# A change to a kernel

A Trainium2 kernel in Tile. Each change is traced through the code before it is run; then its result is given, and at the end why.

## The inputs

From the reference program:

~~~python
D_MODEL = 1024
BATCH = 1
SEQ = 1024
DEPTH = 1
HEAD_DIM = 64
N_Q_HEADS = 8
N_KV_HEADS = 2
Q_REP = N_Q_HEADS // N_KV_HEADS
ATTN_WIDTH = N_Q_HEADS * HEAD_DIM
KV_WIDTH = N_KV_HEADS * HEAD_DIM
WINDOW = 128
ATTN_BLOCK = 128
N_GMLP_GROUPS = 8
GMLP_WIDTH = D_MODEL - ATTN_WIDTH
GMLP_GROUP_DIM = GMLP_WIDTH // N_GMLP_GROUPS
CHUNK = 128
MIX_WIDTH = ATTN_WIDTH + GMLP_WIDTH
IN_WIDTH = ATTN_WIDTH + 2 * KV_WIDTH + 2 * GMLP_WIDTH
N_EXPERTS = 32
TOP_K = 4
D_FF = D_MODEL
SWIGLU_LIMIT = 7.0
SWIGLU_ALPHA = 1.702
MOE_BLOCK = 128
LN_EPS = 1e-5
DEEPNORM_ALPHA = (2.0 * DEPTH) ** 0.25
DEEPNORM_BETA = (8.0 * DEPTH) ** -0.25
NEG_INF = -1e30
kernel_name = "hybrid_swa_sink_gmlp_moe_deepnorm"
~~~

The reference program's inputs, by name, type and shape:

~~~text
x: float32 [1, 1024, 1024]
w_in: float32 [1, 1024, 1792]
b_in: float32 [1, 1792]
sinks: float32 [1, 8]
ln_v_g: float32 [1, 512]
ln_v_b: float32 [1, 512]
w_spatial: float32 [1, 8, 128, 128]
b_spatial: float32 [1, 8, 128]
w_out: float32 [1, 1024, 1024]
b_out: float32 [1, 1024]
ln1_g: float32 [1, 1024]
ln1_b: float32 [1, 1024]
w_router: float32 [1, 1024, 32]
b_router: float32 [1, 32]
w_gate: float32 [1, 32, 1024, 1024]
b_gate: float32 [1, 32, 1024]
w_up: float32 [1, 32, 1024, 1024]
b_up: float32 [1, 32, 1024]
w_down: float32 [1, 32, 1024, 1024]
b_down: float32 [1, 32, 1024]
ln2_g: float32 [1, 1024]
ln2_b: float32 [1, 1024]
~~~

## The kernel

This version passes the check below. Parts that the changes do not touch are left out, as marked.

~~~python
import math
from contextlib import ExitStack
import concourse.bass as bass
import concourse.tile as tile
from concourse import mybir
from concourse._compat import with_exitstack
F32 = mybir.dt.float32
F32R = mybir.dt.float32r
F16 = mybir.dt.float16
I32 = mybir.dt.int32
AF = mybir.ActivationFunctionType
OP = mybir.AluOpType
AX = mybir.AxisListType
PSUM = bass.MemoryType.PSUM
DRAM = bass.MemoryType.DRAM
S, D, NB = 1024, 1024, 8
ALPHA = 2.0 ** 0.25
EPS = 1e-5
NEG = -1e30
SENT = -3.0e38
BIG = 3.0e38
NE = 32
LIMIT = 7.0
HS, WS, ZS = 2.0 ** 4, 2.0 ** 10, 2.0 ** 8
G2S = 2.0 ** 11
# ... lines 26 to 34 stand in the diff
CAP = [CAP[r] for r in ORDER]
NFL = NE * 12
class Layer:
    def __init__(self, tc, ctx, a):
        self.tc, self.nc, self.a = tc, tc.nc, a
        self.base = ctx.enter_context(tc.tile_pool(name="base", bufs=1))
        self.dram = ctx.enter_context(tc.tile_pool(name="dram", bufs=1, space=DRAM))
    def consts(self):
        nc, p, a = self.nc, self.base, self.a
        self.iden = p.tile([128, 128], F32, name="iden")
        self.amask = p.tile([128, 2, 128], F32, name="amask")
        ones = self.amask[:, 0]
        nc.gpsimd.memset(ones, 1.0)
        nc.gpsimd.affine_select(self.iden, ones, pattern=[[-1, 128]], compare_op=OP.is_equal, fill=0.0,
                                base=0, channel_multiplier=1)
        self.i4 = p.tile([128, 32], F32, name="i4")
        nc.gpsimd.tensor_copy(self.i4, self.iden[:, 0:32])
        for g in range(1, 4):
            nc.gpsimd.tensor_add(self.i4, self.i4, self.iden[:, 32 * g:32 * g + 32])
        self.mhalf = p.tile([128, 8], F32, name="mhalf")
        nc.gpsimd.memset(self.mhalf, -0.5)
        self.iden16 = p.tile([128, 128], F16, name="iden16")
        nc.gpsimd.tensor_copy(self.iden16, self.iden)
        self.ones16 = p.tile([128, 128], F16, name="ones16")
        nc.gpsimd.memset(self.ones16, 1.0)
        self.below = p.tile([128, 128], F16, name="below")
        nc.gpsimd.affine_select(self.below, self.ones16, pattern=[[1, 128]], compare_op=OP.is_gt, fill=0.0,
                                base=0, channel_multiplier=-1)
        self.iota1 = p.tile([128, 256], F16, name="iota1")
        nc.gpsimd.iota(self.iota1, pattern=[[1, 256]], base=1, channel_multiplier=0,
                       allow_small_or_imprecise_dtypes=True)
        self.dummy = p.tile([128, 2], F32, name="dummy")
        nc.gpsimd.iota(self.dummy[:, 0:1], pattern=[[1, 1]], base=S, channel_multiplier=1,
                       allow_small_or_imprecise_dtypes=True)
        nc.gpsimd.tensor_scalar(self.dummy[:, 1:2], self.dummy[:, 0:1], -1.0, None, op0=OP.mult)
        self.tri = p.tile([96, 32], F32, name="tri")
        self.ibd = p.tile([96, 96], F32, name="ibd")
        nc.sync.dma_start(self.ibd, a["slots"])
        for g in range(3):
            gs = slice(32 * g, 32 * g + 32)
            nc.gpsimd.affine_select(self.tri[gs], ones[gs, 0:32], pattern=[[-1, 32]], compare_op=OP.is_gt,
                                    fill=0.0, base=0, channel_multiplier=1)
        nc.gpsimd.memset(self.amask, 0.0)
        nc.gpsimd.affine_select(self.amask[:, 0], self.amask[:, 0], pattern=[[1, 128]], compare_op=OP.is_gt,
                                fill=NEG, base=0, channel_multiplier=-1)
        nc.gpsimd.affine_select(self.amask[:, 1], self.amask[:, 1], pattern=[[-1, 128]], compare_op=OP.is_ge,
                                fill=NEG, base=0, channel_multiplier=1)
        self.ecol = p.tile([32, 1], F16, name="ecol")
        nc.gpsimd.iota(self.ecol, pattern=[[1, 1]], base=0, channel_multiplier=1,
                       allow_small_or_imprecise_dtypes=True)
        self.LG = p.tile([128, NB, 36], F32, name="LG")
        nc.gpsimd.memset(self.LG, SENT)
        self.T8 = p.tile([128, NB, 8], F32, name="T8")
        nc.gpsimd.memset(self.T8, SENT)
        self.M = p.tile([128, NB, NE], F16, name="M")
        self.cum = p.tile([128, NB + 1, NE], F16, name="cum")
        nc.gpsimd.memset(self.cum[:, 0], 0.0)
        self.TS = p.tile([96, NB, 128], F16, name="TS")
        self.FH = p.tile([128, NB], F32, name="FH")
# ... lines 94 to 100 left out
    def mixer(self):
# ... lines 102 to 105 left out
        self.v = keep.tile([128, NB, 128], F32, name="v")
        self.u = keep.tile([128, 4, S], F32, name="u")
        self.g = keep.tile([128, NB, 512], F32, name="g")
        self.stages()
        with ExitStack() as right:
            def pool(n):
                return right.enter_context(tc.tile_pool(name=n, bufs=1, side="right"))
            self.pl = pool("pl")
            with ExitStack() as main:
                self.px, self.pwt = (main.enter_context(tc.tile_pool(name=n, bufs=1, side="right")) for n in ("px", "pwt"))
                raw = ExitStack()
                self.prw = raw.enter_context(tc.tile_pool(name="prw", bufs=1, side="right"))
# ... lines 118 to 120 left out
        self.pb = self.left.enter_context(tc.tile_pool(name="pb", bufs=1))
        self.blocks()
    def project(self, raw):
        tc, nc, a = self.tc, self.nc, self.a
        px, pl, pwt, prw, ps = self.px, self.pl, self.pwt, self.prw, self.ps
        nc.gpsimd.memset(self.kbd[0:64, 1], 0.0)
        nc.gpsimd.memset(self.kbd[64:128, 0], 0.0)
        ORD = ["q0", "q1", "k", "g0", "q2", "g1", "q3", "v", "u0", "u1", "u2", "u3"]
        TCOL = {"q0": 0, "q1": 1, "q2": 2, "q3": 3, "k": 4, "v": 5, "u0": 6, "u1": 7, "u2": 8, "u3": 9}
# ... lines 130 to 137 left out
        def split_w(n):
            t = RW.pop(n)
# ... lines 140 to 146 left out
            W.setdefault(units[n][0], []).append((wh, wl))
# ... lines 148 to 156 left out
        def t_mm(i):
            h = seq[i][0]
            (wh, wl), = W.pop(i)
            pt = ps.tile([128, 512], F32, name="psp", bufs=2)
# ... lines 161 to 165 left out
        def t_out(i, pt):
# ... lines 167 to 171 left out
            elif pc == "k":
                for z in range(2):
                    zs = slice(64 * z, 64 * z + 64)
                    nc.vector.tensor_scalar(self.kbd[zs, z, hs], pt[zs], self.bT[zs, c:c + 1], None, op0=OP.add)
            elif pc == "v":
                vt = pl.tile([128, 4, 128], F32, name="vt", bufs=1)
                nc.scalar.activation(vt.rearrange("p a b -> p (a b)"), pt, AF.Identity, bias=self.bT[:, c:c + 1])
                def back():
                    pv = ps.tile([128, 4, 128], F32, name="pst", bufs=2)
# ... lines 181 to 183 left out
                slots.setdefault(i + 1, []).append(back)
            else:
                nc.scalar.activation(self.u[:, c - 6, hs], pt, AF.Gelu_apprx_tanh, bias=self.bT[:, c:c + 1])
        def m_block(i, t, w):
            h, pc = seq[i]
            b, n = 4 * h + t, int(pc[1])
            pm = ps.tile([128, 512], F32, name="psp", bufs=2)
# ... lines 191 to 202 left out
        def ln1(b):
# ... lines 204 to 207 left out
            nc.vector.tensor_reduce(st[:, 0], g, axis=AX.X, op=OP.add)
            nc.vector.tensor_scalar(st[:, 1], st[:, 0], 1.0 / 64, None, op0=OP.mult)
            nc.vector.tensor_sub(g, g, bc(st[:, 1]))
            nc.scalar.activation(sq, g, AF.Square)
        def ln2(b):
            g, st, sq = LN[b]
            nc.vector.tensor_reduce(st[:, 2], sq, axis=AX.X, op=OP.add)
            nc.vector.tensor_scalar(st[:, 2], st[:, 2], 1.0 / 64, EPS, op0=OP.mult, op1=OP.add)
            nc.gpsimd.tensor_tensor(st[:, 3], st[:, 2], self.mhalf, op=OP.pow)
        def ln3(b):
            g, st, sq = LN.pop(b)
# ... lines 219 to 221 left out
        slots = {}
        def later(i, f, *x):
            slots.setdefault(i, []).append(lambda: f(*x))
        P = len(ORD)
        for h in range(2):
            i0 = P * h + ORD.index("g1") + 1
# ... lines 228 to 257 left out
        for i, (h, pc) in enumerate(seq):
# ... lines 259 to 264 left out
            else:
                w = W.pop(i)
# ... lines 267 to 284 left out
            for f in slots.pop(i, []):
# ... lines 286 to 289 left out
    def small_loads(self, pl):
# ... lines 291 to 300 left out
        for g in range(8):
            nc.gpsimd.affine_select(self.wsT[:, g], self.wsT[:, g], pattern=[[1, 128]], compare_op=OP.is_ge, fill=0.0,
                                    base=0, channel_multiplier=-1)
        nc.gpsimd.dma_start(self.bs, a["bs_rep"])
    def stages(self):
        nc, a, p, ps = self.nc, self.a, self.pk, self.ps
# ... lines 307 to 313 left out
        MX = self.MX = {}
        def blocks(b):
            return [(0, b - 1), (1, b)] if b else [(0, b)]
        def scores_mm(b, c):
            k0 = max(b - 1, 0) * 128
            nk = 256 if b else 128
            pp = PS[b, c] = ps.tile([128, 2, 256], F32, name="psc", bufs=2)
            nc.tensor.matmul(pp[:, :, :nk], self.q[:, c, 128 * b:128 * b + 128], self.kbd[:, :, k0:k0 + nk],
                             start=True, stop=True)
        def scores_max(b, c):
# ... lines 324 to 329 left out
            s, st, pp = P[b], ST[b], PS.pop((b, c))
            for z in range(2):
                i = 2 * c + z
                nc.vector.tensor_tensor_reduce(out=s[:, c, z, :nk], in0=pp[:, z, :nk], in1=m0, scale=0.125,
                                               scalar=self.sink[:, i:i + 1], op0=OP.add, op1=OP.max,
                                               accum_out=st[:, 0, i:i + 1])
        def exps(b):
            nk = 256 if b else 128
            s, st = P[b], ST[b]
            nc.vector.tensor_scalar(st[:, 1], st[:, 0], -1.0, None, op0=OP.mult)
# ... lines 340 to 344 left out
        def weigh(b):
            nk = 256 if b else 128
            s, st = P[b], ST.pop(b)
            nc.vector.tensor_add(st[:, 4], st[:, 3], st[:, 2])
            nc.vector.reciprocal(st[:, 4], st[:, 4])
            for i in range(8):
                nc.vector.tensor_scalar(s[:, i // 2, i % 2, :nk], s[:, i // 2, i % 2, :nk], st[:, 4, i:i + 1], None,
                                        op0=OP.mult)
        def turn(b):
            s = P.pop(b)
            for i, kb in blocks(b):
                for z in range(2):
                    pp = ps.tile([128, 4, 128], F32, name="pst", bufs=2)
# ... lines 358 to 365 left out
        def attend_mm(b):
            mh, ml = mixed(b)
            po = PS[b] = ps.tile([128, 4, 128], F32, name="pso", bufs=2)
            n = len(blocks(b))
            for i, kb in blocks(b):
                for z in range(2):
                    nc.tensor.matmul(po[64 * z:64 * z + 64], self.v[:, kb, 64 * z:64 * z + 64], PT.pop((b, i, z)),
                                     start=(i == 0), stop=(i == n - 1))
            nc.scalar.copy(mh[:, 0:4], po)
        def attend_ml(b):
            mh, ml = MX[b]
            nc.vector.tensor_sub(ml[:, 0:4], PS.pop(b), mh[:, 0:4].bitcast(F32))
        def gate(b):
            mh, ml = mixed(b)
            pg = ps.tile([128, 4, 128], F32, name="pso", bufs=2)
# ... lines 381 to 389 left out
        def gate_cp(b):
            mh, ml = mixed(b)
            sg = PS.pop((b, "g"))
            nc.scalar.copy(mh[:, 4:8], sg)
            nc.vector.tensor_sub(ml[:, 4:8], sg, mh[:, 4:8].bitcast(F32))
        for f in (scores_mm, scores_max, exps, gate_cp, weigh, turn, attend_mm, attend_ml, gate):
            setattr(self, f.__name__, f)
    def start_out(self):
        tc, nc, a = self.tc, self.nc, self.a
        pt = self.pt = self.left.enter_context(tc.tile_pool(name="pt", bufs=1))
        XB = self.XB = {}
        def load_xb(b):
            XB[b] = pt.tile([128, D], F32, name="xb", bufs=2)
            nc.sync.dma_start(XB[b], a["x"][b])
# ... lines 404 to 407 left out
        self.load_xb, self.wo_piece = load_xb, wo_piece
        self.wo = [wo_piece(m) for m in range(5)]
    def weights(self):
# ... lines 411 to 413 left out
        def wo_split(m):
# ... lines 415 to 418 left out
            if m < 3:
                self.wo.append(self.wo_piece(m + 5))
        for m in range(4):
            wo_split(m)
        self.turn(1)
        self.gate(1)
        self.gate_cp(1)
        for m in range(4, 8):
            wo_split(m)
            if m == 4:
                self.load_xb(0)
    def blocks(self):
        nc, a = self.nc, self.a
        pb, pt, ps = self.pb, self.pt, self.ps
        XB, MX = self.XB, self.MX
        woh, wol = self.woh, self.wol
        bout = self.row(pb, "b_out", D, nc.sync)
        l1g = self.row(pb, "ln1_g", D)
        l1b = self.row(pb, "ln1_b", D)
        brow = self.row(pb, "b_router", 32)
        wr = pb.tile([128, 8, 32], F32, name="wr")
        nc.gpsimd.dma_start(wr, a["w_r"])
        H, PO, HT, PL, TK = {}, {}, {}, {}, {}
        def xb_mul(b):
            nc.scalar.mul(XB[b], XB[b], ALPHA)
        def xb_add(b):
            nc.gpsimd.tensor_add(XB[b], XB[b], bout)
        def out_mm(b, n):
            mh, ml = MX[b]
            po = PO[b, n] = ps.tile([128, 512], F32, name="psp", bufs=2)
            for k in (4, 5, 6, 7, 0, 1, 2, 3):
                nc.tensor.matmul(po, mh[:, k], woh[n][:, k], start=(k == 4), stop=False)
                nc.tensor.matmul(po, ml[:, k], woh[n][:, k], start=False, stop=False)
                nc.tensor.matmul(po, mh[:, k], wol[n][:, k], start=False, stop=(k == 3))
        def out_add(b, n):
            x = XB[b]
            cs = slice(512 * n, 512 * n + 512)
            nc.vector.tensor_add(x[:, cs], PO.pop((b, n)), x[:, cs])
            if n == 0:
                HT[b] = pb.tile([128, 2, 6], F32, name="bn", bufs=2), pb.tile([128, 4], F32, name="mv", bufs=2)
            nc.vector.bn_stats(HT[b][0][:, n], x[:, cs])
            if n:
                self.scale1(*HT[b])
        def norm1(b):
            x = XB[b]
# ... lines 464 to 470 stand in the diff
            h = XB[b]
            hi = pt.tile([128, 2, D], F16, name="t4k", bufs=3)
            nc.scalar.activation(hi[:, 0], h, AF.Copy, scale=HS)
            nc.vector.scalar_tensor_tensor(hi[:, 1], h, HS, hi[:, 0], op0=OP.mult, op1=OP.subtract,
                                           accum_out=self.FH[:, b:b + 1])
            rows = slice(128 * b, 128 * b + 128)
            nc.sync.dma_start(self.htab[rows], hi.rearrange("p a d -> p (a d)"))
            nc.sync.dma_start(self.h32[rows], h)
            ha = pt.tile([128, D], F32, name="t4k", bufs=3)
# ... lines 480 to 486 stand in the diff
                for c in range(4):
                    k = 4 * n + c
                    nc.tensor.transpose(pp[:, c], h[:, 128 * k:128 * k + 128], self.iden)
                nc.scalar.copy(hT[:, 4 * n:4 * n + 4], pp)
        def route2(b):
            hT = H.pop(b)
            pp = PL[b] = ps.tile([128, 512], F32, name="pst", bufs=2)
            for k in range(8):
                gs = slice(32 * (k % 4), 32 * (k % 4) + 32)
                nc.tensor.matmul(pp[gs, :128], wr[:, k], hT[:, k], start=(k < 4), stop=(k >= 4),
                                 tile_position=(0, 32 * (k % 4)))
        def route2b(b):
            lp = pb.tile([128, 128], F32, name="lp", bufs=1)
            nc.vector.tensor_copy(lp, PL[b][:, :128])
            PL[b] = lp
        def route3(b):
            p2 = ps.tile([128, 512], F32, name="psc", bufs=2)
            nc.tensor.matmul(p2[:, :32], PL.pop(b), self.i4, start=True, stop=True)
            lg = self.LG[:, b, 0:NE]
            nc.vector.tensor_add(lg, p2[:, :32], brow)
            t8 = pb.tile([128, 8], F32, name="t8", bufs=2)
            nc.vector.max(t8, lg)
            gt = pb.tile([128, 44], F32, name="gt", bufs=1)
            nc.vector.tensor_scalar(gt[:, 32:33], t8[:, 0:1], -1.0, None, op0=OP.mult)
            nc.scalar.activation(gt[:, 0:32], lg, AF.Exp, bias=gt[:, 32:33])
            nc.scalar.activation(gt[:, 36:40], t8[:, 0:4], AF.Exp, bias=gt[:, 32:33], accum_out=gt[:, 33:34])
            nc.vector.tensor_copy(self.T8[:, b, 0:4], t8[:, 0:4])
            mr = pb.tile([128, 36], F32, name="mr", bufs=2)
            nc.vector.match_replace(out=mr, in_to_replace=self.T8[:, b], in_values=self.LG[:, b], imm_value=BIG)
            mk = self.M[:, b]
            nc.vector.tensor_scalar(mk, mr[:, 0:NE], 1.0e38, None, op0=OP.is_gt)
            nc.vector.tensor_add(self.cum[:, b + 1], self.cum[:, b], mk)
            TK[b] = gt
        def route4(b):
            gt, mk = TK.pop(b), self.M[:, b]
            p3 = ps.tile([128, 512], F32, name="pst", bufs=2)
            nc.tensor.matmul(p3[:, :32], self.below, mk, start=True, stop=False)
            nc.tensor.matmul(p3[:, :32], self.ones16, self.cum[:, b], start=False, stop=True)
            nc.vector.reciprocal(gt[:, 34:35], gt[:, 33:34])
            nc.vector.scalar_tensor_tensor(gt[:, 0:32], gt[:, 0:32], gt[:, 34:35], mk, op0=OP.mult, op1=OP.mult)
            sk = TK[b] = pb.tile([128, 96], F16, name="sk", bufs=2)
            nc.vector.tensor_copy(sk[:, 32:64], gt[:, 0:32])
            nc.vector.tensor_sub(gt[:, 0:32], gt[:, 0:32], sk[:, 32:64])
            nc.vector.tensor_scalar(sk[:, 64:96], gt[:, 0:32], G2S, None, op0=OP.mult)
            nc.vector.scalar_tensor_tensor(sk[:, 0:32], p3[:, :32], 1.0, mk, op0=OP.add, op1=OP.mult)
        def route5(b):
            p4 = ps.tile([128, 1024], F16, name="pst", bufs=2)
            nc.tensor.transpose(p4[:96, :128], TK.pop(b), self.iden16)
            nc.vector.tensor_copy(self.TS[:, b], p4[:96, :128])
        s = self
        xb_mul(0)
        xb_add(0)
        for b in range(NB + 3):
            def do(f, blk, *x):
                if 0 <= blk < NB:
                    f(blk, *x)
            if b:
                for c in (0, 1):
                    do(s.scores_mm, b + 1, c)
                for c in (0, 1):
                    do(s.scores_max, b + 1, c)
            do(norm1, b - 1)
            if b:
                do(xb_mul, b)
                do(xb_add, b)
                if b > 1:
# ... lines 553 to 558 stand in the diff
                for c in (2, 3):
                    do(s.scores_max, b + 1, c)
                do(s.exps, b + 1)
            do(route2b, b - 2)
            do(norm2, b - 1)
            do(out_mm, b, 0)
# ... lines 565 to 571 stand in the diff
            if b == 0:
                s.attend_mm(1)
                s.attend_ml(1)
            do(out_mm, b, 1)
            if b:
# ... lines 577 to 592 stand in the diff
        w = self.pk.tile([32, 4], F32, name="chw")
        row = self.pk.tile([32, NE], F32, name="chr")
        pr = ps.tile([128, 512], F32, name="pst", bufs=2)
        nc.tensor.matmul(pr[:32, :NE], self.ones16[:, :32], part, start=True, stop=True)
        nc.tensor.matmul(pr[:32, 64:65], part, self.ones16[:, 0:1], start=True, stop=True)
        nc.vector.tensor_copy(row, pr[:32, :NE])
        nc.vector.tensor_copy(w[:, 0:1], pr[:32, 64:65])
        eq = self.pk.tile([32, NE], F32, name="cheq")
        nc.vector.scalar_tensor_tensor(eq, row, w[:, 0:1], self.tri[:32], op0=OP.is_equal, op1=OP.mult)
        nc.vector.scalar_tensor_tensor(eq, row, w[:, 0:1], eq, op0=OP.is_gt, op1=OP.add, accum_out=w[:, 1:2])
# ... lines 603 to 608 stand in the diff
        nc.vector.tensor_copy(self.early, pe[0:1, 0:2])
        nc.vector.tensor_sub(w[:, 2:3], sel[:, 0:1], sel[:, 1:2])
# ... lines 611 to 618 stand in the diff
            if s == NE:
                pieces.append((None, 0, 0))
            prev = [("d", s - 2, 0), ("d", s - 2, 1), ("d", s - 1, 0), ("d", s - 1, 1)]
            for t, (j, hf) in enumerate(((s, 0), (s + 1, 0), (s, 1), (s + 1, 1))):
                if s == NE and t == 2:
                    pieces.append((None, 0, 0))
                for pc in (("g", j, hf), ("u", j, hf), prev[t]):
                    if 0 <= pc[1] < NE:
                        at[pc] = len(pieces)
                        pieces.append(pc)
        self.E, self.BI, self.RAW = {}, {}, {}
    def load(self, i):
        nc, a, E, BI = self.nc, self.a, self.E, self.BI
        if (i, 0) in self.RAW or not 0 <= i < len(self.pieces) or self.pieces[i][0] is None:
            return
        kind, j, hf = self.pieces[i]
        if j not in E:
            src = self.early[0:1, j:j + 1] if j < 2 else self.slot_e[0:1, j:j + 1]
            E[j] = nc.sync.value_load(src, min_val=0, max_val=NE - 1)
            BI[j] = self.praw.tile([128, 24], F32, name="bi", bufs=6)
            nc.sync.dma_start(BI[j], a["b_e"][bass.ds(E[j], 1)].rearrange("o p c -> p (o c)"))
        src = a["w_" + kind][bass.ds(E[j], 1), hf].rearrange("o p k c -> p (o k) c")
        for z in range(2):
            w = self.RAW[i, z] = self.praw.tile([128, 4, 512], F32, name="raw", bufs=RB)
            nc.sync.dma_start(w, src[:, 4 * z:4 * z + 4])
    def rank(self):
        nc, p, ps = self.nc, self.pm, self.psr
        self.V = p.tile([128, NB, NE, 4], F16, name="V")
        nc.gpsimd.memset(self.V[:, :, :, 1:2], 1.0)
        nc.gpsimd.iota(self.V[:, :, :, 0:1], pattern=[[128, NB], [0, NE], [0, 1]], base=0, channel_multiplier=1,
                       allow_small_or_imprecise_dtypes=True)
        self.PP = p.tile([128, NB, NE], F16, name="PP")
        w = p.tile([96, 8], F32, name="rkw")
        row = p.tile([128, NE], F32, name="crow")
        tot = p.tile([128, 3, NE], F16, name="tot")
        nc.vector.tensor_copy(tot, self.cum[:, NB:NB + 1].to_broadcast([128, 3, NE]))
        pr = ps.tile([128, 512], F32, name="pr", bufs=2)
        nc.tensor.matmul(pr[:, :NE], self.ones16, tot[:, 0], start=True, stop=False)
        nc.tensor.matmul(pr[:, :NE], self.ones16[:32], self.bump[:, 0], start=False, stop=True)
        nc.tensor.matmul(pr[:96, 64:65], tot.rearrange("p a e -> p (a e)"), self.ones16[:, 0:1], start=True, stop=False)
        nc.tensor.matmul(pr[:96, 64:65], self.bump.rearrange("p a e -> p (a e)"), self.ones16[:32, 0:1], start=False, stop=True)
        nc.tensor.matmul(pr[:32, 65:66], tot[:, 0], self.ones16[:, 0:1], start=True, stop=True)
        nc.vector.tensor_copy(row, pr[:, :NE])
        nc.vector.tensor_copy(w[:, 0:1], pr[:96, 64:65])
        eq = p.tile([96, NE], F32, name="eq")
        nc.vector.scalar_tensor_tensor(eq, row[:96], w[:, 0:1], self.tri, op0=OP.is_equal, op1=OP.mult)
        nc.vector.scalar_tensor_tensor(eq, row[:96], w[:, 0:1], eq, op0=OP.is_gt, op1=OP.add,
# ... lines 666 to 670 left out
        pe = ps.tile([128, 512], F32, name="pr", bufs=2)
        nc.tensor.matmul(pe[0:1, 0:32], self.ecol, perm[0:32, 0:32], start=True, stop=True)
        nc.tensor.matmul(pe[0:1, 32:64], cnt, perm[0:32, 0:32], start=True, stop=True)
        self.slot_e = p.tile([1, NE], I32, name="slot_e")
        nc.vector.tensor_copy(self.slot_e, pe[0:1, 0:32])
        self.slot_c = p.tile([1, NE], F32, name="slot_c")
        nc.vector.tensor_copy(self.slot_c, pe[0:1, 32:64])
        self.over = p.tile([1, NE + 1], F32, name="over")
        self.first = p.tile([1, NE], F32, name="first")
        for j in range(NE):
            nc.gpsimd.memset(self.first[:, j:j + 1], float(CAP[j]))
        nc.gpsimd.tensor_sub(self.over[:, 0:NE], self.slot_c, self.first)
        for g in range(2):
            pv = ps.tile([128, 4, 128], F32, name="pv", bufs=2)
            for i in range(4):
                nc.tensor.matmul(pv[:, i, :96], self.TS[:, 4 * g + i], perm, start=True, stop=True)
            nc.vector.tensor_copy(self.PP[:, 4 * g:4 * g + 4], pv[:, :, 0:32])
            for i in range(2):
                nc.vector.tensor_copy(self.V[:, 4 * g:4 * g + 4, :, 2 + i], pv[:, :, 32 + 32 * i:64 + 32 * i])
    def moe(self):
        tc, nc, a, pm, ps = self.tc, self.nc, self.a, self.pw, self.psm
        IDX, GW, XG, XT, HID, YT = {}, {}, {}, {}, {}, {}
        def subs(j):
            n = CAP[j]
            return [(0, min(n, 128))] + ([(128, n - 128)] if n > 128 else [])
        def onehot(j):
            n = CAP[j]
            oh = OH[j] = pm.tile([128, NB, n], F16, name="oh", bufs=1)
            nc.vector.tensor_tensor(oh, self.iota1[:, None, :n].to_broadcast([128, NB, n]),
                                    self.PP[:, :, j:j + 1].to_broadcast([128, NB, n]), op=OP.is_equal)
        def rows_of(j):
            oh = OH.pop(j)
            pt = ps.tile([128, 512], F32, name="pt", bufs=2)
            for i, (o, m) in enumerate(subs(j)):
                p4 = PT[j, o] = pt[:, 4 * i:4 * i + 4]
                for b in range(NB):
                    nc.tensor.matmul(p4[:m], oh[:, b, o:o + m], self.V[:, b, j], start=(b == 0), stop=(b == NB - 1))
        def index(j):
            for o, m in subs(j):
                t = pm.tile([128, 4], F32, name="ixf", bufs=4)
                v = nc.gpsimd if IXP else nc.vector
                if IXP:
                    nc.scalar.copy(t[:m], PT.pop((j, o))[:m])
# ... lines 714 to 724 stand in the diff
                nc.gpsimd.indirect_dma_start(out=x[:m], out_offset=None, in_=self.htab,
                                             in_offset=bass.IndirectOffsetOnAxis(ap=IDX[j, o][:m], axis=0))
        XP = {}
        def xpose(j, o, m):
            if o == 0:
                XT[j] = pm.tile([128, 2, 8, CAP[j]], F16, name=f"xt{j % 2}", bufs=XB)
            x = XG.pop((j, o))
            for z in range(2):
                pt = XP[j, o, z] = ps.tile([128, 8, 128], F16, name="pt", bufs=2)
                for k in range(8):
                    nc.tensor.transpose(pt[:, k, :m], x[:m, z * D + 128 * k:z * D + 128 * k + 128],
                                        self.iden16[:m, :m])
        def xcopy(j, o, m):
            for z in range(2):
                nc.scalar.copy(XT[j][:, z, :, o:o + m], XP.pop((j, o, z))[:, :, :m])
        pieces, at, RAW, BI, load = self.pieces, self.at, self.RAW, self.BI, self.load
        W, OH, PT, PG = {}, {}, {}, {}
        nfl = [0]
        self.FL = self.pm.tile([128, NFL], F32, name="FL")
        def hi(i, z):
            if z == 0:
                W[i] = pm.tile([128, 2, 8, 512], F16, name="wsp", bufs=WB)
            nc.scalar.activation(W[i][:, 0, 4 * z:4 * z + 4], RAW[i, z], AF.Copy, scale=WS)
        def lo(i, z):
            t = W[i][:, :, 4 * z:4 * z + 4]
            nc.vector.scalar_tensor_tensor(t[:, 1], RAW.pop((i, z)), WS, t[:, 0], op0=OP.mult, op1=OP.subtract,
                                           accum_out=self.FL[:, nfl[0]:nfl[0] + 1])
            nfl[0] += 1
        def mm(out, w, x, fc):
            n = 0
            for k in range(8):
                for wz, xz in ((0, 0), (0, 1), (1, 0)):
                    nc.tensor.matmul(out, w[:, wz, k, 128 * fc:128 * fc + 128], x[:, xz, k], start=(n == 0), stop=(n == 23))
                    n += 1
        def bc(t, c0, nf, n):
            return t[:, c0:c0 + nf, None].to_broadcast([128, nf, n])
        def groups(j):
            nf = 4 if CAP[j] <= 128 else 2
            return [(f, nf) for f in range(0, 4, nf)]
        def multiply(i):
            kind, j, hf = pieces[i]
            n = CAP[j]
            w = W.pop(i)
            x = (HID if kind == "d" else XT)[j]
            for f, nf in groups(j):
                pt = ps.tile([128, 512], F32, name="p" + kind, bufs=2)
# ... lines 771 to 774 left out
        def evac(k, out, src, bi, c, nf, n):
            if k in EVA:
                for q in range(nf):
                    nc.scalar.activation(out[:, q], src[:, q], AF.Identity, scale=1.0 / (HS * WS), bias=bi[:, c + q:c + q + 1])
            else:
                nc.vector.scalar_tensor_tensor(out, src, 1.0 / (HS * WS), bc(bi, c, nf, n), op0=OP.mult, op1=OP.add)
        def tmp(nm, n, nf):
            return pm.tile([128, 512], F32, name=nm, bufs=2)[:, :nf * n].rearrange("p (f n) -> p f n", n=n)
        def gate1(j, hf, f, nf):
            n, c = CAP[j], 4 * hf + f
            gv = GV[j, c] = tmp("gv", n, nf)
            evac("g", gv, PG.pop(("g", j, hf, f)), BI[j], c, nf, n)
            nc.vector.tensor_scalar(gv, gv, LIMIT, None, op0=OP.min)
        def gate2(j, c):
            nc.scalar.activation(GV[j, c], GV[j, c], AF.Gelu_apprx_sigmoid)
        def glu1(j, hf, f, nf):
            n, c = CAP[j], 4 * hf + f
            if c == 0:
                HID[j] = pm.tile([128, 2, 8, n], F16, name=f"hid{j % 2}", bufs=2)
            uv = UV[j, c] = tmp("uv", n, nf)
            evac("u", uv, PG.pop(("u", j, hf, f)), BI[j], 8 + c, nf, n)
            nc.vector.tensor_scalar(uv, uv, LIMIT, -LIMIT, op0=OP.min, op1=OP.max)
        def glu3(j, c):
            nc.vector.scalar_tensor_tensor(UV[j, c], UV[j, c], 1.0, GV[j, c], op0=OP.add, op1=OP.mult)
        def glu4(j, c, nf):
            nc.scalar.activation(HID[j][:, 0, c:c + nf], UV[j, c], AF.Copy, scale=ZS)
        def glu5(j, c, nf):
            h = HID[j][:, :, c:c + nf]
            nc.vector.scalar_tensor_tensor(h[:, 1], UV[j, c], ZS, h[:, 0], op0=OP.mult, op1=OP.subtract)
        def down(j, hf, f, nf):
            n = CAP[j]
            c = 4 * hf + f
            if c == 0:
                YT[j] = pm.tile([128, 8, n], F32, name="yt", bufs=1)
            nc.vector.scalar_tensor_tensor(YT[j][:, c:c + nf], PG.pop(("d", j, hf, f)), 1.0 / (ZS * WS),
                                           bc(BI[j], 16 + c, nf, n), op0=OP.mult, op1=OP.add)
        YP = {}
        def turn(j, o, m):
            for g in range(2):
                pt = YP[j, o, g] = ps.tile([128, 4, 128], F32, name="pt", bufs=2)
                for i in range(4):
                    nc.tensor.transpose(pt[:m, i], YT[j][:, 4 * g + i, o:o + m], self.iden)
        def combine(j, o, m):
            y = pm.tile([128, D], F32, name="y", bufs=2)
            for g in range(2):
                nc.scalar.activation(y[:m, 512 * g:512 * g + 512], YP.pop((j, o, g))[:m].rearrange("p a b -> p (a b)"),
                                     AF.Copy, scale=GW[j, o][:m])
            nc.gpsimd.indirect_dma_start(out=self.acc, out_offset=bass.IndirectOffsetOnAxis(ap=IDX[j, o][:m], axis=0),
                                         in_=y[:m], in_offset=None, compute_op=OP.add)
        LA, LD = LALD
        n = len(pieces)
# ... lines 826 to 836 stand in the diff
            for nm in names:
                for f, x in ev.pop((i, nm), []):
                    f(*x)
        for i in range(LD):
            load(i)
        for i in range(-6, n + 4):
            run(i, "index", "turn", "xpose")
            kind, j, hf = pieces[i - 1] if 0 < i <= n else (None, 0, 0)
            gr = groups(j)
            sp = [(i + LA, z) for z in range(2)] if 0 <= i + LA < n and pieces[i + LA][0] else []
            def each(k, fn, *x):
                if kind == k:
                    for f, nf in gr:
                        fn(*[{"j": j, "hf": hf, "f": f, "nf": nf, "c": 4 * hf + f}[q] for q in x])
            for st in SEQ[kind]:
                if st == "h0" or st == "h1":
                    for x in sp[int(st[1]):int(st[1]) + 1]:
                        hi(*x)
                elif st == "l0" or st == "l1":
                    for x in sp[int(st[1]):int(st[1]) + 1]:
                        lo(*x)
                elif st == "g1":
                    each("g", gate1, "j", "hf", "f", "nf")
                elif st == "g2":
                    each("g", gate2, "j", "c")
                elif st == "u1":
                    each("u", glu1, "j", "hf", "f", "nf")
                elif st == "u3":
                    each("u", glu3, "j", "c")
                elif st == "u4":
                    each("u", glu4, "j", "c", "nf")
                elif st == "u5":
                    each("u", glu5, "j", "c", "nf")
                elif st == "d1":
                    each("d", down, "j", "hf", "f", "nf")
                else:
                    run(i, st)
            if 0 <= i < n and pieces[i][0]:
                multiply(i)
            run(i, "rows_of")
            if i == n - LD - 1:
                nc.sync.dma_start(self.l2g, a["ln2_g"].to_broadcast([128, D]))
                nc.sync.dma_start(self.l2b, a["ln2_b"].to_broadcast([128, D]))
            if i >= 0:
                load(i + LD)
        assert not ev
    def rescue(self):
        tc, nc, a, pm = self.tc, self.nc, self.a, self.pm
        with tc.tile_pool(name="psq", bufs=1, space=PSUM) as ps:
            bad = pm.tile([128, NFL + NB], F32, name="bad")
            nc.vector.tensor_scalar(bad[:, :NFL], self.FL, 0.0, 0.0, op0=OP.mult, op1=OP.not_equal)
            nc.vector.tensor_scalar(bad[:, NFL:], self.FH, 0.0, 0.0, op0=OP.mult, op1=OP.not_equal)
# ... lines 889 to 892 left out
            pt = ps.tile([128, 512], F32, name="pa", bufs=1)
# ... lines 894 to 898 left out
            nc.vector.tensor_scalar(self.over[:, NE:], ok[0:1], -1.0, 1.0, op0=OP.mult, op1=OP.add)
# ... lines 900 to 903 left out
        with tc.If(some > 0):
            with tc.tile_pool(name="rq", bufs=1) as p, tc.tile_pool(name="psq2", bufs=1, space=PSUM) as ps:
# ... lines 906 to 909 left out
                nc.vector.tensor_scalar(first, first, ok, None, op0=OP.mult)
# ... lines 911 to 916 left out
                for k in range(NB):
# ... lines 918 to 920 left out
                with tc.If(allr > 0):
                    for b in range(NB):
                        x = p.tile([128, D], F32, name="x", bufs=2)
                        nc.sync.dma_start(x, self.h32[128 * b:128 * b + 128])
                        nc.vector.tensor_scalar(x, x, ALPHA, None, op0=OP.mult)
                        nc.sync.dma_start(self.acc[128 * b:128 * b + 128], x)
                with tc.For_i(0, NE, 1) as j:
                    vj = p.tile([128, NB, 4], F16, name="vj")
                    nc.vector.tensor_copy(vj, self.V[:, :, bass.ds(j, 1)].rearrange("p b o c -> p b (o c)"))
                    pj = p.tile([128, NB], F32, name="pj")
                    nc.vector.tensor_copy(pj, self.PP[:, :, bass.ds(j, 1)].rearrange("p b o -> p (b o)"))
                    at = p.tile([128, 1], F32, name="at")
# ... lines 933 to 936 left out
                    nk = nc.values_load(nblk[0:1, bass.ds(j, 1)], min_val=0, max_val=NB)
                    with tc.For_i(0, nk, 1):
                        self.block(p, ps, vj, pj, at, e, bi)
                self.final()
    def block(self, p, ps, vj, pj, at, e, bi):
        nc, a = self.nc, self.a
        io = p.tile([128, 128], F32, name="io")
        nc.vector.tensor_scalar(io, self.iota1[:, :128], at, None, op0=OP.add)
        nc.vector.tensor_scalar(at, at, 128.0, None, op0=OP.add)
        oh = p.tile([128, NB, 128], F16, name="oh")
        for b in range(NB):
            nc.vector.tensor_scalar(oh[:, b], io, pj[:, b:b + 1], None, op0=OP.is_equal)
        pt = ps.tile([128, 512], F32, name="pa", bufs=1)
        for b in range(NB):
            nc.tensor.matmul(pt[:, :4], oh[:, b], vj[:, b], start=(b == 0), stop=(b == NB - 1))
# ... lines 952 to 954 left out
        nc.vector.scalar_tensor_tensor(t[:, 0:1], t[:, 1:2], self.dummy[:, 1:2], t[:, 0:1], op0=OP.mult, op1=OP.add)
        nc.vector.tensor_scalar(ix, t[:, 0:1], self.dummy[:, 0:1], None, op0=OP.add)
        gw = p.tile([128, 1], F32, name="gw")
        nc.vector.scalar_tensor_tensor(gw, t[:, 3:4], 1.0 / G2S, t[:, 2:3], op0=OP.mult, op1=OP.add)
# ... lines 959 to 961 left out
        def turn(src, name):
            dst = p.tile([128, NB, 128], F32, name=name)
            for g in range(2):
                pp = ps.tile([128, 4, 128], F32, name="pb", bufs=2)
# ... lines 966 to 969 left out
        def product(kind, hf, rhs, name):
            w = p.tile([128, 8, 512], F32, name="w", bufs=2)
            nc.sync.dma_start(w, a["w_" + kind][bass.ds(e, 1), hf].rearrange("o p k c -> p (o k) c"))
            pp = ps.tile([128, 4, 128], F32, name=name, bufs=1)
# ... lines 974 to 981 left out
        for hf in range(2):
# ... lines 983 to 991 left out
            nc.vector.scalar_tensor_tensor(hid[:, 4 * hf:4 * hf + 4], uv, 1.0, gv, op0=OP.add, op1=OP.mult)
# ... lines 993 to 997 left out
        nc.vector.tensor_scalar(y, y, gw, None, op0=OP.mult)
        nc.gpsimd.indirect_dma_start(out=self.acc, out_offset=bass.IndirectOffsetOnAxis(ap=ix, axis=0),
                                     in_=y.rearrange("p a b -> p (a b)"), in_offset=None, compute_op=OP.add)
    BY_DVE = (6, 7)
    def final(self):
        nc, a, p = self.nc, self.a, self.pf
        x = [p.tile([128, D], F32, name=f"x{b}") for b in range(NB)]
        st = p.tile([128, NB, 2, 6], F32, name="bn")
        mv = p.tile([128, 4, NB], F32, name="mv")
        def col(k, b):
            return mv[:, k, b:b + 1]
        def stats(b):
# ... lines 1010 to 1012 left out
            nc.vector.tensor_scalar(col(1, b), col(1, b), EPS, None, op0=OP.add)
            nc.gpsimd.tensor_tensor(col(2, b), col(1, b), self.mhalf[:, 0:1], op=OP.pow)
        def scale(b):
            if b in self.BY_DVE:
                nc.vector.scalar_tensor_tensor(x[b], x[b], col(0, b), self.l2g, op0=OP.subtract, op1=OP.mult)
                nc.vector.scalar_tensor_tensor(x[b], x[b], col(2, b), self.l2b, op0=OP.mult, op1=OP.add)
            else:
                nc.vector.tensor_scalar(col(3, b), col(0, b), col(2, b), -1.0, op0=OP.mult, op1=OP.mult)
# ... lines 1021 to 1024 left out
        def add(b):
# ... lines 1026 to 1028 left out
        for b in range(NB):
            nc.sync.dma_start(x[b], self.acc[128 * b:128 * b + 128])
        for i in range(NB + 3):
            for f, d in ((stats, 0), (scale, 1), (mul, 2), (add, 3)):
                if 0 <= i - d < NB:
                    f(i - d)
    def scale1(self, st, mv):
        nc = self.nc
        nc.vector.bn_aggr(mv[:, 0:2], st)
        nc.vector.tensor_scalar(mv[:, 1:2], mv[:, 1:2], EPS, None, op0=OP.add)
        nc.gpsimd.tensor_tensor(mv[:, 2:3], mv[:, 1:2], self.mhalf[:, 0:1], op=OP.pow)
    def scale2(self, mv):
        self.nc.vector.tensor_scalar(mv[:, 3:4], mv[:, 0:1], mv[:, 2:3], -1.0, op0=OP.mult, op1=OP.mult)
    def run(self):
        tc = self.tc
        with tc.manual_schedule():
# ... lines 1045 to 1048 left out
            with ExitStack() as self.left:
                self.pk = self.left.enter_context(tc.tile_pool(name="pk", bufs=1))
                self.ps = self.left.enter_context(tc.tile_pool(name="psx", bufs=1, space=PSUM))
                self.mixer()
            with tc.tile_pool(name="pm", bufs=1) as self.pm:
                with tc.tile_pool(name="psr", bufs=1, space=PSUM) as self.psr:
# ... lines 1055 to 1057 left out
                with tc.tile_pool(name="pw", bufs=1) as self.pw, tc.tile_pool(name="psm", bufs=1, space=PSUM) as self.psm:
                    self.moe()
                self.held.close()
                with tc.tile_pool(name="pf", bufs=1) as self.pf:
# ... lines 1062 to 1094 left out
    slots = np.full((3, 32, 3, NE), -1.0, np.float32)
# ... lines 1096 to 1112 left out
~~~

## The check

Each version is built for the chip and then run in the instruction-level simulator with its race detector on. The run must end, and the outputs must be finite and agree with the reference within bounds. A version can fail by a data race, a semaphore race, a deadlock, NaN or inf, wrong values, a read of memory that it has not written, or a refusal by the build. The simulator fills memory that was never written with NaN and refuses most reads of bytes that still belong to an earlier tile. Tile gives a tile its slot at its first write; tiles of one tag take their slots in the order in which the code first writes them, while other ready work may be reordered; a deadlock over slots is found when the kernel is built.

## Change 1, to the kernel above

~~~diff
--- before.py
+++ after.py
@@ -26,9 +26,9 @@
 CAP = [256, 244, 216, 204, 192, 186, 180, 172, 164, 160, 154, 150, 148, 144, 140, 136,
        132, 130, 126, 124, 120, 118, 114, 110, 106, 104, 102, 98, 96, 92, 88, 80]
 XB, WB, RB, GB, LALD = 1, 3, 6, 4, (2, 4)
-EVA, IXP = "", 0
+EVA, IXP = "g", 1
 EX = ["combine", "xcopy", "onehot", "gather"]
-SEQ = {"g": ["g1", "h0", "l0", "g2", "h1", "l1"] + EX, "u": ["u1", "h0", "l0", "u3", "u4", "h1", "l1", "u5"] + EX,
+SEQ = {"g": ["g1", "h0", "g2", "h1", "l0", "l1"] + EX, "u": ["u1", "h0", "h1", "u3", "l0", "u4", "l1", "u5"] + EX,
        "d": ["d1", "h0", "h1", "l0", "l1"] + EX, None: ["h0", "h1", "l0", "l1"] + EX}
 PAIRS = [0, 8, 7, 9, 6, 10, 5, 11, 4, 12, 3, 13, 2, 14, 1, 15]
 ORDER = [r for i in PAIRS for r in (i, NE - 1 - i)]
@@ -464,7 +464,7 @@
             st, mv = HT.pop(b)
             self.scale2(mv)
             nc.scalar.activation(x, x, AF.Identity, scale=mv[:, 2:3], bias=mv[:, 3:4])
-            nc.gpsimd.tensor_mul(x, x, l1g)
+            (nc.vector if b == NB - 1 else nc.gpsimd).tensor_mul(x, x, l1g)
         def norm2(b):
             nc.vector.tensor_add(XB[b], XB[b], l1b)
         def norm3(b):
@@ -480,7 +480,7 @@
             nc.gpsimd.tensor_scalar(ha, h, ALPHA, None, op0=OP.mult)
             nc.sync.dma_start(self.acc[rows], ha)
         def route1(b):
-            h = XB.pop(b)
+            h = XB[b]
             hT = H[b] = pt.tile([128, 8, 128], F32, name="t4k", bufs=3)
             for n in range(2):
                 pp = ps.tile([128, 4, 128], F32, name="psc", bufs=2)
@@ -553,6 +553,10 @@
                     do(s.attend_ml, b)
             do(route5, b - 3)
             do(route2, b - 2)
+            if b == NB - 1:
+                self.chosen()
+                for i in range(3):
+                    self.load(i)
             if b:
                 for c in (2, 3):
                     do(s.scores_mm, b + 1, c)
@@ -565,7 +569,8 @@
             do(out_add, b, 0)
             if b:
                 do(s.weigh, b + 1)
-            do(norm3, b - 1)
+            if b < NB:
+                do(norm3, b - 1)
             do(route3, b - 2)
             if b:
                 do(s.gate, b + 1)
@@ -577,16 +582,17 @@
                 do(s.turn, b + 1)
                 do(s.gate_cp, b + 1)
             do(route1, b - 1)
+            if b == NB:
+                norm3(b - 1)
             do(out_add, b, 1)
             if b:
                 do(s.attend_mm, b + 1)
             do(route4, b - 2)
+            do(s.load_xb, b + 1)
             if b == NB - 2:
                 self.held.close()
                 self.praw = self.held.enter_context(self.tc.tile_pool(name="praw", bufs=1, side="right"))
-            if b == NB - 1:
-                self.choose(NB - 2)
-            do(s.load_xb, b + 1)
+                self.choose(NB - 3)
     def choose(self, b):
         nc, p, ps = self.nc, self.base, self.ps
         part = self.cum[:, b]
@@ -603,6 +609,10 @@
         sel = self.pk.tile([32, 2], F16, name="chs")
         nc.vector.tensor_scalar(sel[:, 0:1], w[:, 1:2], 0.0, None, op0=OP.is_equal)
         nc.vector.tensor_scalar(sel[:, 1:2], w[:, 1:2], NE - 1.0, None, op0=OP.is_equal)
+        self.sel = w, sel
+    def chosen(self):
+        nc, p, ps = self.nc, self.base, self.ps
+        w, sel = self.sel
         pe = ps.tile([128, 512], F32, name="pst", bufs=2)
         nc.tensor.matmul(pe[0:1, 0:2], self.ecol, sel, start=True, stop=True)
         self.early = p.tile([1, 2], I32, name="early")
@@ -611,8 +621,6 @@
         self.bump = p.tile([32, 3, NE], F16, name="bump")
         for g in range(3):
             nc.vector.tensor_scalar(self.bump[:, g], self.iden[:32, :NE], w[:, 2:3], 2048.0, op0=OP.mult, op1=OP.mult)
-        for i in range(3):
-            self.load(i)
     def plan(self):
         pieces, at = self.pieces, self.at = [], {}
         for s in range(0, NE + 2, 2):
@@ -714,11 +722,10 @@
                 else:
                     nc.vector.tensor_copy(t[:m], PT.pop((j, o))[:m])
                 ix = IDX[j, o] = pm.tile([128, 1], I32, name="ix", bufs=16)
-                v.scalar_tensor_tensor(t[:m, 0:1], t[:m, 1:2], self.dummy[:m, 1:2], t[:m, 0:1],
-                                               op0=OP.mult, op1=OP.add)
+                v.tensor_scalar(t[:m, 0:1], t[:m, 1:2], self.dummy[:m, 1:2], t[:m, 0:1], op0=OP.mult, op1=OP.add)
                 v.tensor_scalar(ix[:m], t[:m, 0:1], self.dummy[:m, 0:1], None, op0=OP.add)
                 gw = GW[j, o] = pm.tile([128, 1], F32, name="gw", bufs=16)
-                v.scalar_tensor_tensor(gw[:m], t[:m, 3:4], 1.0 / G2S, t[:m, 2:3], op0=OP.mult, op1=OP.add)
+                v.tensor_scalar(gw[:m], t[:m, 3:4], 1.0 / G2S, t[:m, 2:3], op0=OP.mult, op1=OP.add)
         def gather(j):
             for o, m in subs(j):
                 x = XG[j, o] = pm.tile([128, 2 * D], F16, name="xg", bufs=GB)
@@ -826,11 +833,12 @@
         ev = {}
         for j in range(NE):
             t = at["g", j, 0]
+            t0 = (-6, -3, 0)[min(j, 2)]
             for k, (f, d) in enumerate(((onehot, 11), (rows_of, 10), (index, 9), (gather, 8))):
-                ev.setdefault((max(t - d, -6 + k), f.__name__), []).append((f, (j,)))
+                ev.setdefault((max(t - d, t0 + k), f.__name__), []).append((f, (j,)))
             for q, (o, m) in enumerate(subs(j)):
                 for f in (xpose, xcopy):
-                    ev.setdefault((max(t - 3 + q, -2 + q), f.__name__), []).append((f, (j, o, m)))
+                    ev.setdefault((max(t - 3 + q, q - 2 if j == 0 else 1), f.__name__), []).append((f, (j, o, m)))
                 for f in (turn, combine):
                     ev.setdefault((at["d", j, 1] + 2 + q, f.__name__), []).append((f, (j, o, m)))
         def run(i, *names):
~~~

### Trace

1. Hunks in diff order.
   - Constants: `EVA="g"`, `IXP=1`, and new `SEQ` orders for "g" and "u".
   - `norm1`: the block-7 multiply by `l1g` goes to VectorE.
   - `route1`: `XB[b]` is no longer popped.
   - Block loop: `chosen()` and three `load` calls at b=7 after `route2`; `norm3(7)` after `route1(7)`; `load_xb` earlier; `choose(5)` at b=6 after `praw` opens.
   - `choose` is split, and `self.sel` carries `w, sel`; PSUM tag `pst` is touched.
   - `index`: `scalar_tensor_tensor` becomes `tensor_scalar` with two pointer scalars.
   - Event table: `t0 = (-6,-3,0)[min(j,2)]` and a new bound for `xpose`/`xcopy`. Tags touched include `oh` (bufs=1) and `pt` (PSUM, bufs=2), with `xg` and `xt*`.

2. Constants. With `EVA="g"`, `gate1` evacuates on ScalarE (`nc.scalar.activation(out[:, q], src[:, q], ... bias=bi[:, c + q:c + q + 1])`). VectorE then clamps `gv`, and `gate2` on ScalarE reads the clamped `gv`. So each "g" trip has ScalarE → VectorE → ScalarE. In the new lists every `h0`/`h1` still precedes its `l0`/`l1`, so `W[i]` exists before `lo`.
   With `IXP=1`, `index` reads PSUM by `nc.scalar.copy`, and GpSimd then sees only SBUF. The Trainium skill's PSUM page bars GpSimd from PSUM, and the copy respects that.

3. `norm1` on VectorE: `x` and `l1g` are SBUF fp32 and used at full partitions, so both inputs start in one quadrant. Legal.

4. Is `XB[7]` still alive for the late `norm3(7)`? `route1` keeps the entry, and `load_xb(b+1)` is guarded by `blk < NB`, so nothing overwrites it at b=8. At a middle trip b=4, `load_xb(5)` takes block 3's slot, whose readers `norm3(3)` and `route1(3)` precede it in the code.
   Tag `t4k` at the end has first writes hi6, ha6, hT6, hT7, hi7, ha7 on three slots. ha7 takes hT6's slot, and hT6 was read by `route2(6)` earlier in trip 8. This closes.

5. Does `choose(5)` read written data? At b=6, `route3(4)` writes `cum[:, 5]` by `self.cum[:, b + 1]` earlier in that trip. The early pair comes from five blocks instead of six. `bump` forces that pair to the first and last ranks, and `over` is formed from `slot_c` against `CAP`, with `rescue` behind it. Part of `rescue` is left out, but its entry depends on `some`. No new fault is printed here.

6. `chosen()` at b=7: `pst` first writes are `route5(4)`, `route2(5)`, then `pe`. `pe` takes the slot of `route5(4)`, already copied to `TS`. PL[5] keeps the other slot until `route2b(5)`. `w` and `sel` sit in `pk` and were written in trip 6. The three loads take six `raw` tiles, and `RB`=6, so no load waits for the expert phase. Closed.

7. `index`: `v.tensor_scalar(t[:m,0:1], t[:m,1:2], self.dummy[:m,1:2], t[:m,0:1], mult, add)` uses two fp32 pointer scalars of one dtype. It computes t1·dummy + t0 as before. The `gw` line likewise has an immediate and an fp32 pointer.

8. Event table by hand. Pieces for s=0: g00=0, u00=1, g10=2, u10=3, g01=4, u01=5, g11=6, u11=7. For s=2: g20=8, u20=9, d00=10, g30=11.
   - j=0: onehot −6, rows_of −5, index −4, gather −3, xpose −2 and −1.
   - j=1 (t=2): onehot max(−9,−3)=−3, rows_of −2, index −1, gather 0, xpose and xcopy at 1. CAP[1]=80, so one sub-block. `multiply(2)` follows at i=2, in time.
   - j=2 (t=8): onehot max(−3,0)=0, rows_of 1, index 2, gather 3, xpose 5 and 6.
   - j=3 (t=11): onehot max(0,0)=0, rows_of 1.
   So `onehot(2)` and `onehot(3)` both fall at i=0, before either `rows_of`, and `oh` has bufs=1.

9. Can `onehot(3)` get its slot? It must wait on VectorE for the matmuls of `rows_of(2)` on TensorE. The old table had the same shape for j=0 and 1 at −6, but there `rows_of(0)` ran at −5, needing only `oh(0)`, `V` and a free `pt` slot. Nothing it needed sat behind the stalled VectorE. At i=1 the surroundings differ, so they need tracing.

10. TensorE order at i=1: `run(i, "index", "turn", "xpose")` issues `xpose(1)`, which fills two `pt` tiles (z=0, 1), both slots of bufs=2. Then comes `multiply(1)`, then `rows_of(2)`, whose `ps.tile(... name="pt", bufs=2)` needs the slot of XP[1,0,0]. That slot is freed by `xcopy(1)` on ScalarE.

11. ScalarE order at i=1 (kind "g", piece 0): `g1` evacuations, `h0`, `g2`, `h1`, then `xcopy(1)` in `EX`. `gate2` reads GV after `nc.vector.tensor_scalar(gv, gv, LIMIT, None, op0=OP.min)`. On VectorE that clamp is at i=1, behind `onehot(3)` of i=0.
    The ring closes: `onehot(3)` waits for `rows_of(2)`; that waits for `xcopy(1)`; that stands behind `gate2`; `gate2` waits for the clamp; the clamp stands behind `onehot(3)`.
    The Trainium skill's tensor engine page says ScalarE and VectorE queues are strict FIFO, and that TensorE reorders only weight loads. The chip therefore cannot slip past this ring.

12. Could scheduling undo it? If the clamp or `xcopy(1)` were hoisted over the stalled entry at build time, the ring would open. `run` uses `tc.manual_schedule()`, which points to code order on each engine, but its definition is not printed.

13. Remaining places. `xcopy(2,0)` at i=5 waits for XT[0] to be released by `multiply(5)`, which needs only W[5] and `pu` slots evacuated at i=4. Gathers for j=2 and 3 take three of four `xg` slots. Both close.

14. Weighing. Values, operand rules and first reads hold throughout the printed hunks. The one fault met is the slot ring over `oh` and `pt` at i=0 to 1. It is certain if code order is kept on each engine and absent if ready work is hoisted. Since slot deadlocks are found at build, the forecast is a deadlock there, with real doubt left by step 12.

Verdict before the run: it deadlocks (chance of passing: 36 in 100).

### Result

The version deadlocked.

~~~text
DeadlockException: Deadlock detected!
Tile oh_3588 (needed by I-3589, InstTensorTensor from kernel.py::707) is waiting for a slot of tag 'oh' (without tag= or offset=, a tile's tag is its name) of pool 'pw' (bufs=1); all of that tag's slots are held by oh_3586.
Tile raw_3996 (needed by I-3997, InstDMACopy from kernel.py::651) is waiting for a slot of tag 'raw' (without tag= or offset=, a tile's tag is its name) of pool 'praw' (bufs=6); all of that tag's slots are held by raw_3467, raw_3469, raw_3692, raw_3694, raw_3856, raw_3858.
Tile pt_3830 (needed by I-3831, InstMatmult from kernel.py::715) is waiting for a slot of tag 'pt' (without tag= or offset=, a tile's tag is its name) of pool 'psm' (bufs=2); all of that tag's slots are held by pt_3697, pt_3706.
If the tiles on a line above must be live at the same time, raise bufs= for their tag or give some of them another tag.
  line 1117, in kernel: with tile.TileContext(nc) as tc:
~~~

## Trying a fix

Steps 8 to 11 found this ring: oh_3588 is `onehot(3)` waiting for the one slot of `oh` held by oh_3586, `onehot(2)`; pt_3830 is `rows_of(2)` waiting behind `xpose(1)`'s pt_3697 and pt_3706. The raw_3996 line is downstream. Here `onehot(3)` is moved out of trip 0.

~~~diff
--- before.py
+++ after.py
@@ -834,5 +834,5 @@
         for j in range(NE):
             t = at["g", j, 0]
-            t0 = (-6, -3, 0)[min(j, 2)]
+            t0 = (-6, -3, 0, 1)[min(j, 3)]
             for k, (f, d) in enumerate(((onehot, 11), (rows_of, 10), (index, 9), (gather, 8))):
                 ev.setdefault((max(t - d, t0 + k), f.__name__), []).append((f, (j,)))
~~~

`onehot(3)` moves to trip 1, behind the clamp and both `lo` calls, so `gate2`, `xcopy(1)` and `rows_of(2)` can finish before it. `rows_of(3)` falls at 2, `index(3)` at 3 and `gather(3)` at 4, well before `xpose(3)` at 8. From j=4 on the old bounds rule. No tile grows. The later trips and the values of the early choice have not run yet, so a hidden fault remains possible. Chance of passing: 84 in 100.

The patched version passed the check.

The pass confirms that giving expert 3 its own bound opens the ring. It does not prove the change's other hunks one by one, and the patched version was not run on a chip. The patch cures the fault for the check: `onehot(3)` really moves. Given up is one trip of lead for expert 3's `onehot`, `rows_of`, `index` and `gather`. From j=4 on, `t - d` is above the new bound, so those events stay.

## Why change 1 failed

The rule is that of slots: with bufs=1, a second tile's first write waits for the last reader of the first, and under code order everything queued on that engine behind the write waits too. Steps 8 to 11 apply it. Before the change the bound was -6 for every expert: `onehot(2)` fell at -3 and `rows_of(2)` at -2, well before `onehot(3)` at 0. The change's bound of 0 for expert 2 removed that distance.

On a chip. The build stops while the instructions are being ordered, so no program exists and nothing reaches a chip.

The trace in hindsight. The forecast was right. Steps 8 to 11 decided it, and they hold. The `raw` line was not forecast; it does not alter the cause. Step 12 rested on the unprinted definition of `manual_schedule`; the result settles that the clamp and `xcopy(1)` were not hoisted over the stall. Step 5 touched `rescue`, which is partly left out. The places closed in steps 2 to 7 stand unchanged in the patched version; of step 13 only the gather for expert 3 moves, from trip 3 to trip 4.

To carry over. When a change moves trip bounds in a hand-ordered pipeline, follow each tile to the tile that takes its slot next, which for a tag with bufs=1 is the next tile after it; check that the last reader of the earlier tile does not wait, through other tags and engines, on work queued behind the first write of the later one.
